# A change to a kernel

A Trainium2 kernel in Tile for eight cores. Each change is traced through the code before it is run; then its result is given, and at the end why.

## The inputs

From the reference program:

~~~python
D_MODEL = 1024
BATCH = 1
SEQ = 512
DEPTH = 1
ATTN_HEADS = 8
ATTN_KV_GROUPS = 2
HEAD_DIM = 64
IDX_HEADS = 4
IDX_DIM = 64
TOPK_MAX = 256
Q_BLOCK = 128
NUM_BUCKETS = 32
MAX_DISTANCE = 128
HGRN_HEADS = 4
HGRN_DIM = 128
HGRN_CHUNK = 64
CONV_W = 512
CONV_K = 3
D_FF = 4 * D_MODEL
ATTN_W = ATTN_HEADS * HEAD_DIM
KV_W = ATTN_KV_GROUPS * HEAD_DIM
HGRN_W = HGRN_HEADS * HGRN_DIM
N_BRANCH = 3
EPS = 1e-6
SPLITS = (ATTN_W, KV_W, KV_W,
          IDX_HEADS * IDX_DIM, IDX_DIM, IDX_HEADS,
          HGRN_W, HGRN_W, HGRN_W, HGRN_W,
          CONV_W, CONV_W, CONV_W,
          N_BRANCH * D_MODEL)
D_IN_PROJ = sum(SPLITS)
kernel_name = "hybrid_dsa_hgrn2_shortconv_block"
_drawn_inputs = setup_float32
def setup_float32(seed: int = 0) -> dict:
    key = jax.random.key(0)
    ks = jax.random.split(key, 16)
    f32 = jnp.float32
    def nrm(k, shape, scale):
        return jax.random.normal(k, shape, f32) * scale
    def gain(k, shape):
        return 1.0 + 0.02 * jax.random.normal(k, shape, f32)
    return {
        'x': nrm(ks[0], (BATCH, SEQ, D_MODEL), 1.0),
        'rel_bias': nrm(ks[1], (NUM_BUCKETS, ATTN_HEADS), 0.5),
        'hgrn_lb': nrm(ks[2], (DEPTH, HGRN_W), 1.0),
        'ln_mix_g': gain(ks[3], (DEPTH, D_MODEL)),
        'w_in': nrm(ks[4], (DEPTH, D_MODEL, D_IN_PROJ), D_MODEL ** -0.5),
        'q_norm_g': gain(ks[5], (DEPTH, HEAD_DIM)),
        'k_norm_g': gain(ks[6], (DEPTH, HEAD_DIM)),
        'hgrn_norm_g': gain(ks[7], (DEPTH, HGRN_DIM)),
        'conv_w': nrm(ks[8], (DEPTH, CONV_K, CONV_W), CONV_K ** -0.5),
        'w_up_attn': nrm(ks[9], (DEPTH, ATTN_W, D_MODEL), ATTN_W ** -0.5),
        'w_up_hgrn': nrm(ks[10], (DEPTH, HGRN_W, D_MODEL), HGRN_W ** -0.5),
        'w_up_conv': nrm(ks[11], (DEPTH, CONV_W, D_MODEL), CONV_W ** -0.5),
        'w_out': nrm(ks[12], (DEPTH, D_MODEL, D_MODEL), D_MODEL ** -0.5),
        'ln_mlp_g': gain(ks[13], (DEPTH, D_MODEL)),
        'w_mlp_up': nrm(ks[14], (DEPTH, D_MODEL, D_FF), D_MODEL ** -0.5),
        'w_mlp_down': nrm(ks[15], (DEPTH, D_FF, D_MODEL), D_FF ** -0.5),
    }
def setup_float32(seed=0):
    import zlib
    import numpy as np
    out = dict(_drawn_inputs(seed))
    spreads = {}
    factors = {'q_norm_g': 8.0, 'k_norm_g': 8.0, 'hgrn_norm_g': 8.0, 'ln_mlp_g': 3.287, 'rel_bias': 5.199}
    for name, (base, spread) in spreads.items():
        noise = np.random.default_rng([zlib.crc32(name.encode()), seed]).standard_normal(out[name].shape)
        drawn = base * np.exp(spread * noise) if base else spread * noise
        out[name] = __import__('jax').numpy.asarray(drawn.astype(out[name].dtype))
    for name, factor in factors.items():
        out[name] = (out[name] * factor).astype(out[name].dtype)
    return out
def setup_inputs():
    return {k: jnp.asarray(v).astype(jnp.bfloat16) for k, v in setup_float32(0).items()}
~~~

## The kernel

This version passes the check below. Parts that the changes do not touch are left out, as marked.

~~~python
import math
import numpy as np
import ml_dtypes
import concourse.bass as bass
from concourse import mybir
BF = mybir.dt.bfloat16
F32 = mybir.dt.float32
AF = mybir.ActivationFunctionType
ALU = mybir.AluOpType
AX = mybir.AxisListType
TAGS = {'z1': 'zA', 'z3': 'zA', 'z2': 'zB', 'lk': 'zB', 'oh': 'o2', 'D': 't10', 'hf': 'cj', 'j2': 'cj',
        'ksq': 'g2a', 'qf': 'g2b', 'qsq': 'g2c', 'ikf': 'g2d', 'tm0': 'g2b', 'tm1': 'g2c', 'tm2': 'g2d',
# ... lines 13 to 19 stand in the diff
ALL8 = ("core_a", "core_b", "hbm")
GRP = [list(range(8))]
def input_shard_spec():
    return {
        "x": (None, ALL8, None),
        "w_up_attn": (None, None, ALL8),
        "w_up_hgrn": (None, None, ALL8),
        "w_up_conv": (None, None, ALL8),
        "w_mlp_up": (None, None, ALL8),
        "w_mlp_down": (None, ALL8, None),
        "conv_w": (None, None, ("core_a", "core_b")),
    }
def _bucket(d):
    d = np.maximum(d, 0)
    df = np.maximum(d, 1).astype(np.float32)
    large = 16 + (np.log(df / np.float32(16)) / np.float32(math.log(8.0)) * np.float32(16)).astype(np.int32)
    large = np.minimum(large, 31)
    return np.where(d < 16, d, large)
def _consts():
    bf = ml_dtypes.bfloat16
    c = {}
    c["ident"] = np.eye(128, dtype=bf)
    j = np.arange(1024)
    oh = np.zeros((33, 1024), dtype=np.float32)
    b = _bucket(511 - j)
    for jj in range(512):
        oh[b[jj], jj] = 1.0
    oh[32, 512:] = 1.0
    c["oh"] = oh.astype(bf)
    q = np.arange(64)
    s = np.arange(256)
    cm = np.zeros((8, 128, 256), dtype=np.float32)
    for r in range(8):
        for hf in range(2):
            t = 64 * r + q
            cm[r, hf * 64:(hf + 1) * 64] = np.where((hf * 256 + s)[None, :] <= t[:, None], 0.0, NEG)
    core = np.zeros((8, 128, 264), dtype=np.float32)
    core[:, :, 0:256] = cm
    core[0::2, :, 256] = NEG
    c["core"] = core.astype(bf)
    rep = np.zeros((128, 128), dtype=np.float32)
    for hf in range(2):
        for i in range(2):
            rep[hf * 64 + q, i * 64 + q] = -NEG
    rv = np.zeros((128, 128), dtype=np.float32)
    for i in range(2):
        rv[i * 64 + 63 - q, i * 64 + q] = 1.0
    m = np.zeros((128, 8, 128), dtype=np.float32)
    i = np.arange(128)
    for l in range(7):
        B = 128 >> l
        same = (i[:, None] // B) == (i[None, :] // B)
        m[:, l, :] = same & ((i[:, None] % B) < B // 2) & ((i[None, :] % B) >= B // 2)
    m[:, 7, :] = np.eye(128)
    pm = np.zeros((128, 2, 128), dtype=np.float32)
    for hf in range(2):
        for h2 in range(2):
            pm[hf * 64 + q, 0, h2 * 64 + q] = 1.0
    pm[q, 1, 64 + q] = 1.0
    pf = pm[:, 0, :].copy()
    sel = np.zeros((128, 4, 64), dtype=np.float32)
    for R in range(8):
        for t in range(4):
            for jj in range(16):
                sel[R * 16 + jj, t, 16 * t + jj] = 1.0
    c["cb"] = np.concatenate([pm.reshape(128, 256), rep, rv, sel.reshape(128, 256), m.reshape(128, 1024)], axis=1).astype(bf)
    eye = np.eye(128, dtype=np.float32)
    c["cf"] = np.concatenate([pf, eye, eye[::-1], np.roll(eye, 64, axis=1)], axis=1)
    return c
def kernel(tc, ins, outs):
    nc = tc.nc
    pid = nc.partition_id()
    grp = pid // 2
# ... lines 93 to 107 stand in the diff
            A.activation(out=out, in_=in_, func=func, **kw)
        def stt(out, in0, scalar, in1, op0, op1, eng=None):
            (eng or V).scalar_tensor_tensor(out=out, in0=in0, scalar=scalar, in1=in1, op0=op0, op1=op1)
        def tt(out, a, b, op, eng=None):
            (eng or V).tensor_tensor(out=out, in0=a, in1=b, op=op)
        def ts(out, a, s1, op0, eng=None, s2=None, op1=None):
            if op1 is None:
                (eng or V).tensor_scalar(out=out, in0=a, scalar1=s1, scalar2=None, op0=op0)
            else:
                (eng or V).tensor_scalar(out=out, in0=a, scalar1=s1, scalar2=s2, op0=op0, op1=op1)
        class Exchange:
            def __init__(self, stream, outs_):
                self.cm = tc.collective(replica_groups=GRP, shared_outs=outs_, sems=len(outs_), stream=stream)
                self.cc = self.cm.__enter__()
                self.free = list(self.cc.sems)
            def send(self, dst, src, **kw):
                recv = self.free.pop(0)
                inc = self.cc.remote_dma_broadcast_einops(dst, src, remote_sem=recv, **kw)
                self.cc.wait_inc(recv, inc, acquire=[dst])
            def close(self):
                self.cm.__exit__(None, None, None)
        W = ins["w_in"][0].rearrange("(a p) d -> p a d", p=128)
        X = ins["x"][0]
        ident = t([128, 128], BF, "ident")
        xc = t([128, 512], BF, "xc")
        g1 = t([128, 512], BF, "g1")
        g2 = t([128, 512], BF, "g2")
        cf = t([128, 4, 128], F32, "cf")
        pairf, identf, antif, swapf = (cf[:, n] for n in range(4))
        widx = t([128, 8, 324], BF, "widx")
        wa = t([128, 8, 768], BF, "wa")
        wh = t([128, 8, 4, 128], BF, "wh")
        rows = t([16, 128], BF, "rows")
        V.memset(rows[:], 0.0)
        negh = t([128, 16], F32, "negh")
        V.memset(negh[:], -0.5)
        tiny = t([128, 16], F32, "tiny")
        act(tiny[:], negh[:], AF.Square)
        for ch in range(2):
            S.dma_start(out=xc[ch * 64:(ch + 1) * 64, :], in_=X[:, ch * 512:(ch + 1) * 512])
        cfv = C["cf"][:].rearrange("p (a b) -> p a b", a=4)
        A.dma_start(out=cf[:, 0:1], in_=cfv[:, 0:1])
        for ch in range(2):
            A.dma_start(out=g1[ch * 64:(ch + 1) * 64, :], in_=ins["ln_mix_g"][0, ch * 512:(ch + 1) * 512].partition_broadcast(64))
        S.dma_start(out=ident[:], in_=C["ident"][:])
        S.dma_start(out=widx[:], in_=W[:, :, 768:1092])
        def load_wh(n):
            S.dma_start(out=wh[:, :, n, :], in_=W[:, :, bass.ds(grp * 128 + (1092 + 512 * n), 128)])
        load_wh(1)
        oh = t([33, 1024], BF, "oh")
        rbx = t([33, 8], BF, "rbx")
        core = t([128, 264], BF, "core")
        V.memset(rbx[32:33, :], NEG)
        S.dma_start(out=oh[:], in_=C["oh"][:])
        S.dma_start(out=rbx[0:32, :], in_=ins["rel_bias"][:, :])
        S.dma_start(out=core[:], in_=C["core"][bass.ds(pid, 1)].rearrange("a p f -> (a p) f"))
        cmask = core[:, 0:256]
        S.dma_start(out=rows[8:11, :], in_=ins["conv_w"][0])
        for n, nm in ((11, "q_norm_g"), (12, "k_norm_g")):
            S.dma_start(out=rows[n:n + 1, :].rearrange("a (b c) -> a b c", b=2), in_=ins[nm][:, :].unsqueeze(1).to_broadcast([1, 2, 64]))
        hrp = t([128, 9, 8, 64], BF, "hrp")
        P.memset(hrp[:, 0], 0.0)
        ika = t([128, 8, 2, 64], BF, "ika")
        kvr = t([128, 8, 4, 64], BF, "kvr")
# ... lines 172 to 179 stand in the diff
            eng.tensor_scalar(out=dst, in0=src, scalar1=inv, scalar2=EPS, op0=ALU.mult, op1=ALU.add)
            tt(dst, dst, negh[0:parts, 0:n], ALU.pow, RP)
        def hx(k):
            return (k % 4) * 2 + k // 4
        ss1 = t([128, 1], F32, "ss1")
        r1 = t([128, 1], F32, "r1")
        j1 = t([128, 512], BF, "j2")
        act(j1[:], xc[:], AF.Square, accum_out=ss1[:])
        pss1 = ps((128, 1))
        mm(pss1[:], pairf, ss1[:])
        rpow(r1[:], pss1[:], 1, inv=1.0 / 1024)
        hf = t([128, 512], F32, "hf32")
        hhi = t([128, 512], BF, "hhi")
        hlo = t([128, 512], BF, "hlo")
        stt(hhi[:], xc[:], r1[:], g1[:], ALU.mult, ALU.mult)
        stt(hf[:], xc[:], r1[:], g1[:], ALU.mult, ALU.mult)
        tt(hlo[:], hf[:], hhi[:], ALU.subtract)
        hTo = t([128, 8, 64], BF, "hTo")
        hTl = t([128, 8, 64], BF, "hTl")
        for n, (src, dst) in enumerate(((hhi, hTo), (hlo, hTl))):
            p = ps((128, 4, 128), BF)
            for j in range(4):
                T.transpose(p[:, j], src[:, j * 128:(j + 1) * 128], ident[:])
            act(dst[:].rearrange("p (a b) c -> p a (b c)", b=2), p[:])
        first.send(hrp[:, 1:9], hTo[:], repeat="R p b f -> S p R b f")
        pik = ps((128, 64))
        for n in range(16):
            k, src = n // 2, (hTo, hTl)[n % 2]
            for i in range(2):
                mm(pik[i * 64:(i + 1) * 64, :], widx[:, k, 256:320], src[:, hx(k), :], n == 0, n == 15)
        ik2 = t([128, 2, 64], BF, "ik2")
        act(ik2[:, 0], pik[:])
        tt(ik2[:, 1], pik[:], ik2[:, 0], ALU.subtract)
        first.send(ika[:], ik2[:], repeat="R p b f -> S p R b f")
        hw = t([128, 5, 8, 64], BF, "hw")
        P.memset(wa[0:1, 0, 512:513], 0.0)
        piq = ps((128, 2, 64))
        for j in range(2):
            for n in range(16):
                k, src = n // 2, (hTo, hTl)[n % 2]
                mm(piq[:, j], widx[:, k, j * 128:(j + 1) * 128], src[:, hx(k), :], n == 0, n == 15)
        piw = ps((128, 4))
        for n in range(16):
            k, src = n // 2, (hTo, hTl)[n % 2]
            for i in range(2):
                mm(piw[i * 64:(i + 1) * 64, :], src[:, hx(k), :], widx[:, k, 320:324], n == 0, n == 15)
# ... lines 226 to 229 left out
        tt(iql[:], piq[:], iqh[:], ALU.subtract)
        act(iw[:], piw[:])
        S.dma_start(out=wa[:, :, 512:768], in_=W[:, :, 512:768])
        S.dma_start(out=hw[:], in_=hrp[:, bass.ds(half * 4, 5)])
        S.dma_start(out=cf[:, 1:4], in_=cfv[:, 1:4])
        S.dma_start(out=wa[:, :, 0:512], in_=W[:, :, 0:512])
# ... lines 236 to 238 left out
        for j in range(2):
            for n, (qq, hl) in enumerate(terms):
                for hf_ in range(2):
                    for i in range(2):
                        r = slice(i * 64, (i + 1) * 64)
                        mm(sc[i][hf_ * 64:(hf_ + 1) * 64, j, :], qq[r, j, :], ika[r, hf_ * 4:(hf_ + 1) * 4, hl, :], n == 0, n == 2)
        rl = [t([128, 2, 256], F32, "rl%d" % i) for i in range(2)]
        s0 = t([128, 256], F32, "s0")
        s0b = t([128, 256], F32, "s0b")
        prev = cmask
        for n in range(4):
            j, i = n // 2, n % 2
            act(rl[i][:, j], sc[i][:, j], AF.Relu)
            dst = (s0, s0b)[n % 2]
            stt(dst[:], rl[i][:, j], iw[:, n:n + 1], prev, ALU.mult, ALU.add)
            prev = dst[:]
        top = t([128, 128], F32, "top")
        wk = t([128, 256], F32, "wk")
        def topk():
            cur = s0b
            for r in range(16):
                V.max(out=top[:, r * 8:(r + 1) * 8], in_=cur[:])
                yield
                if r < 15:
                    V.match_replace(out=wk[:], in_to_replace=top[:, r * 8:(r + 1) * 8], in_values=cur[:], imm_value=-3.0e38)
# ... lines 264 to 266 left out
        def step(n=1):
            for _ in range(n):
                next(rounds, None)
        pz = ps((128, 2, 256))
        for k in range(8):
            mm(pz[:, 0], wh[:, k, 1], hrp[:, 1:5, hx(k), :], k == 0, k == 7)
        cols = t([128, 16], F32, "cols")
        pr2 = ps((128, 16), BF)
        T.transpose(pr2[:], rows[:], ident[0:16, 0:16])
        act(cols[:, 8:16], pr2[:, 8:16])
        gqk = t([128, 1], F32, "gqk")
        stt(gqk[:], cols[:, 11:12], 0.125, cols[:, 12:13], ALU.mult, ALU.mult)
        bvs = t([8, 1024], BF, "bvs")
        for c2 in range(2):
            pb = ps((8, 512))
            mm(pb[:], rbx[:], oh[:, c2 * 512:(c2 + 1) * 512])
            act(bvs[:, c2 * 512:(c2 + 1) * 512], pb[:])
        bvd = dpool.tile([8, 1024], BF, name="bvd")
        A.dma_start(out=bvd[:], in_=bvs[:])
        pkv = ps((128, 256))
        for k in range(8):
            for i in range(2):
                mm(pkv[i * 64:(i + 1) * 64, :], hTo[:, hx(k), :], wa[:, k, 512:768], k == 0, k == 7)
        kvo = t([128, 4, 64], BF, "kvo")
        kf = t([64, 2, 64], F32, "kf")
        kss = t([64, 2], F32, "kss")
        junk = t([64, 64], F32, "junk")
        for g in range(2):
            act(junk[:], pkv[0:64, g * 64:(g + 1) * 64], AF.Square, accum_out=kss[:, g:g + 1])
        act(kf[:].rearrange("p a b -> p (a b)"), pkv[0:64, 0:128])
        act(kvo[:, 2:4].rearrange("p a b -> p (a b)"), pkv[:, 128:256])
        rpow(kss[:], kss[:], 2, 64, inv=1.0 / 64, eng=P)
        kn = t([64, 2, 2, 64], F32, "kn")
# ... lines 300 to 332 stand in the diff
        rep = cb[:, 256:384]
# ... lines 334 to 342 stand in the diff
            src = bass.AP(base.tensor, base.offset + i * 1024, [[1, 64], [2048, 4], [1, 512]])
            S.dma_start(out=bias[i * 64:(i + 1) * 64], in_=src)
        wt = t([128, 8, 3, 128], BF, "wt")
        for n in (1, 2, 0):
# ... lines 347 to 358 stand in the diff
            dv = D[:, l].rearrange("p (n b) -> p n b", b=B)
            h = B // 2
            gm = gv[:, :, h - 1:h].to_broadcast([128, 256 // B, h])
            tt(dv[:, :, 0:h], gm, gv[:, :, 0:h], ALU.subtract, eng)
            if eng is V:
                step()
# ... lines 365 to 420 stand in the diff
                for rr in range(2):
                    mm(pih[rr * 64:(rr + 1) * 64, a], hrp[:, 1 + 2 * a + rr, hx(k), :], wh[:, k, 2], k == 0, k == 7)
        ih = t([128, 2, 128], BF, "ih")
        iv = t([128, 2, 128], BF, "iv")
        act(ih[:], pih[:])
        piw2 = ps((128, 2, 256))
        for a in range(2):
# ... lines 428 to 451 stand in the diff
            for k in range(8):
                mm(p[:, 0:2], wc[:, k, n], hw[:, 0, hx(k), 62:64], k == 0, k == 7)
            for k in range(8):
                mm(p[:, 2:258], wc[:, k, n], hw[:, 1:5, hx(k), :], k == 0, k == 7)
# ... lines 456 to 493 stand in the diff
                    mm(p[:, l4], XK[:, l + 1, c], XQ[:, l + 1, c])
                else:
# ... lines 496 to 561 stand in the diff
            pL = pLs[j]
            mx = pool.tile([128, 1], F32, name="mx%d" % j)
            V.tensor_reduce(out=mx[:], in_=pL[:], axis=AX.X, op=ALU.max, negate=True)
            pes[j] = t([128, 512], BF, "pe%d" % j)
            sms[j] = pool.tile([128, 1], F32, name="sm%d" % j)
            act(pes[j][:], pL[:], AF.Exp, bias=mx[:], accum_out=sms[j][:])
        def norm(j):
            sm = sms[j]
            V.reciprocal(out=sm[:], in_=sm[:])
# ... lines 571 to 642 stand in the diff
            p = ps()
            for _ in range(n):
                mm(p[:], wmu[:, 0, 0:128], wmu[:, 1, :])
        for b in (1, 2):
            p = ps()
            for k in range(4):
                mm(p[:], wu[:, b, k], yr[:, 2 * k:2 * k + 2, b - 1, :], k == 0, k == 3)
            stt(tm[b][:], tau[:, b], 1.0, p[:], ALU.add, ALU.mult)
        tt(tm[1][:], tm[1][:], tm[2][:], ALU.add)
        p = ps()
        for k in range(4):
            mm(p[:], wu[:, 0, k], yar[:, :, k, :], k == 0, k == 3)
        stt(tm[0][:], tau[:, 0], 1.0, p[:], ALU.add, ALU.mult)
# ... lines 656 to 661 stand in the diff
        frs = [t([64, 8, 256], BF, "fr%d" % c) for c in range(4)]
        fin = Exchange("fin", [h2r[:, 0], h2r[:, 1]] + [r[:] for r in rcs] + [f[:] for f in frs])
        px = ps()
        mm(px[:], ident2[:], xc[:], True, False)
        warm(8)
        for k in range(8):
            for ch in range(2):
                mm(px[ch * 64:(ch + 1) * 64, :], mixr[:, k, :], wo[:, k, ch * 512:(ch + 1) * 512], False, k == 7)
        x2 = t([128, 512], F32, "x2")
        x2g = t([128, 512], F32, "x2g")
        j2 = t([128, 512], BF, "j2")
        ss2 = t([128, 1], F32, "ss2")
        act(j2[:], px[:], AF.Square, scale=0.5, accum_out=ss2[:])
        stt(x2g[:], px[:], 0.5, g2[:], ALU.mult, ALU.mult)
        pss = ps((128, 1))
        mm(pss[:], pairf, ss2[:])
        warm(4)
        r2 = t([128, 1], F32, "r2")
        rpow(r2[:], pss[:], 1, inv=1.0 / 1024)
        h2 = t([128, 512], BF, "h2")
        ts(h2[:], x2g[:], r2[:], ALU.mult)
        act(x2[:], px[:], scale=0.5)
        h2T = t([128, 4, 2, 64], BF, "h2T")
        for jj in range(2):
            ph2 = ps((128, 2, 128), BF)
            for j in range(2):
                T.transpose(ph2[:, j], h2[:, (2 * jj + j) * 128:(2 * jj + j + 1) * 128], ident[:])
# ... lines 689 to 691 left out
            else:
                V.tensor_copy(out=dst, in_=ph2[:])
            fin.send(h2r[:, jj], h2T[:, 2 * jj:2 * jj + 2].rearrange("p a b c -> p (a b) c"), repeat="R p b f -> S p R b f")
# ... lines 695 to 697 left out
        for jj in range(2):
            for f in range(4):
                for n in range(4):
                    j, h_ = 2 * jj + n // 2, n % 2
                    mm(pf[f][:], wmu[:, h_ * 4 + j, f * 128:(f + 1) * 128], h2r[:, jj, :, n, :], jj == 0 and n == 0, jj == 1 and n == 3)
        for f in range(4):
            rr = t([128, 512], F32, "rr%d" % (f % 2))
            ts(rr[:], pf[f][:], 0.0, ALU.max)
            act(aT[:, f].rearrange("p (u s j) -> p s u j", u=4, s=8), rr[:].rearrange("p (s u j) -> p s u j", u=4, s=8), AF.Square)
        ov = outs[0][0].rearrange("(r t) c -> t r c", t=64)
        def down_half(c, u2):
            p = ps((128, 2, 256))
            for u in range(2):
                for f in range(4):
                    u4 = u2 * 2 + u
                    mm(p[:, u], aT[:, f, u4 * 128:(u4 + 1) * 128], wmd[:, f, c * 256:(c + 1) * 256], f == 0, f == 3)
# ... lines 714 to 716 left out
            else:
                V.tensor_copy(out=parts[c][:, 2:4], in_=p[:])
                fin.send(rcs[c][:], parts[c][:], rearrange="R (S j) a c -> S (R j) a c")
        def down_first():
            pd = [ps((128, 256)) for _ in range(4)]
            parts[0] = t([128, 4, 256], BF, "part0")
            for f in range(4):
                for u4 in range(4):
                    mm(pd[u4][:], aT[:, f, u4 * 128:(u4 + 1) * 128], wmd[:, f, 0:256], f == 0, f == 3)
            for u4 in range(4):
                if u4 % 2 == 0:
                    act(parts[0][:, u4], pd[u4][:])
                else:
                    V.tensor_copy(out=parts[0][:, u4], in_=pd[u4][:])
            fin.send(rcs[0][:], parts[0][:], rearrange="R (S j) a c -> S (R j) a c")
        parts = {}
        fos = [t([128, 256], BF, "fo%d" % c) for c in range(2)]
        def total(c):
            r = slice((c // 2) * 64, (c // 2 + 1) * 64)
            p = ps((128, 256))
            for u4 in range(4):
                mm(p[r, :], sel[:, u4, :], rcs[c][:, u4, :], u4 == 0, u4 == 3)
            fo = fos[c % 2][r, :]
            tt(fo, p[r, :], x2[r, (c % 2) * 256:(c % 2 + 1) * 256], ALU.add)
            fr = frs[c]
            fin.send(fr[:], fo, repeat="R p f -> S p R f")
            S.dma_start(out=ov[:, :, c * 256:(c + 1) * 256], in_=fr[:])
# ... lines 744 to 755 left out
~~~

## The check

Each version is built for the chip and then run in the instruction-level simulator with its race detector on. The run must end, and the outputs must be finite and agree with the reference within bounds. A version can fail by a data race, a semaphore race, a deadlock, NaN or inf, wrong values, a read of memory that it has not written, or a refusal by the build. The simulator fills memory that was never written with NaN and refuses most reads of bytes that still belong to an earlier tile. Tile gives a tile its slot at its first write; tiles of one tag take their slots in the order in which the code first writes them, while other ready work may be reordered; a deadlock over slots is found when the kernel is built.

## Change 1, to the kernel above

~~~diff
--- before.py
+++ after.py
@@ -13,7 +13,7 @@
         'kn': 't4a', 'yar': 't4a', 'XK': 't4b', 'aT': 't4b', 'E': 't5', 'wc': 't6a', 'wt': 't6b',
         'x2g': 'bvs', 'yhs': 'hg', 'jo': 'th', 'h2': 's0', 'h2T': 'gt', 'mix': 'wk', 'widx': 't5',  'part0': 'hf32', 'part1': 'g2a', 'part2': 'hf32', 'part3': 'g2a',
         'fr0': 't6a', 'fr1': 't6b', 'fr2': 't5', 'fr3': 'XQ', 'rc0': 'rl0', 'rc1': 'rl1', 'rc2': 'lf', 'rc3': 'o2',
-        'wa': 't16', 'wo': 't16', 'MR': 't10', 'yr': 't8c', 'c0': 'ccs1', 'c1': 'ccs2', 'hhi': 'pe0', 'hlo': 'pe1', 'hTl': 'pe2', 'kf': 'k2', 'x2': 'k2',
+        'wa': 't16', 'wo': 't16', 'MR': 't10', 'yr': 't8c', 'u': 'ccs1', 'hhi': 'pe0', 'hlo': 'pe1', 'hTl': 'pe2', 'kf': 'k2', 'x2': 'k2',
         'rr0': 'zA', 'rr1': 'zB', 'wh': 't8c', 'h2r': 't8c'}
 EPS = 1e-6
 NEG = -1e30
@@ -93,15 +93,19 @@
     half = pid % 2
     C = {k: nc.inline_tensor(v, name="c_" + k) for k, v in _consts().items()}
     sb = tc.sbuf_pool(name="sb", bufs=1)
-    pp = tc.psum_pool(name="pp", bufs=8)
+    pp = tc.psum_pool(name="pp", bufs=1)
     dr = tc.tile_pool(name="dr", bufs=1, space=bass.MemoryType.DRAM)
     V, A, P, T, S = nc.vector, nc.scalar, nc.gpsimd, nc.tensor, nc.sync
     RP = nc.gpsimd
     with sb as pool, pp as psum, dr as dpool, tc.manual_schedule():
         def t(shape, dt, name):
             return pool.tile(shape, dt, name=name, tag=TAGS.get(name, name))
-        def ps(shape=(128, 512), dt=F32):
-            return psum.tile(list(shape), dt, name="ps")
+        turn = list(range(8))
+        def ps(shape=(128, 512), dt=F32, b=None):
+            if b is None:
+                b = turn.pop(0)
+                turn.append(b)
+            return psum.tile(list(shape), dt, name="ps", tag="bank%d" % b)
         def mm(out, lhsT, rhs, start=True, stop=True):
             T.matmul(out, lhsT=lhsT, rhs=rhs, start=start, stop=stop)
         def act(out, in_, func=AF.Copy, **kw):
@@ -172,8 +176,7 @@
         first = Exchange("in", [hrp[:, 1:9], ika[:], kvr[:]])
         onesf = t([128, 256], F32, "onesf")
         P.memset(onesf[:], 1.0)
-        selm = t([128, 512], BF, "selm")
-        P.memset(selm[:], 0.0)
+        selm = t([128, 256], BF, "selm")
         qbd = t([128, 4, 128], BF, "qbd")
         P.memset(qbd[:], 0.0)
         def rpow(dst, src, n, parts=128, inv=1.0, eng=V):
@@ -300,33 +303,39 @@
         tt(kn[:], kf[:].unsqueeze(2).to_broadcast([64, 2, 2, 64]), kss[:].unsqueeze(2).unsqueeze(3).to_broadcast([64, 2, 2, 64]), ALU.mult, P)
         for k in range(8):
             mm(pz[:, 1], wh[:, k, 1], hw[:, 1:5, hx(k), :], k == 0, k == 7)
+        pq = ps((64, 512))
+        pqh = ps((128, 256))
+        pk = ps((128, 2, 64))
         z1 = t([128, 512], F32, "z1")
         z2 = t([128, 512], F32, "z2")
         z3 = t([128, 512], F32, "z3")
         lf = t([128, 512], F32, "lf")
-        lk = t([128, 512], F32, "lk")
+        tz = t([128, 512], F32, "tz")
         kk = t([128, 512], BF, "kk")
         pzf = pz[:].rearrange("p a b -> p (a b)")
         act(z1[:], pzf, AF.Abs)
         act(z2[:], z1[:], AF.Exp, scale=-1.0)
-        pk = ps((128, 2, 64))
         for g in range(2):
             T.transpose(pk[:, g], kn[:, g].rearrange("p a b -> p (a b)"), identf[0:64, 0:64])
         act(kvo[:, 0:2], pk[:], scale=gqk[:])
         act(z3[:], z2[:], AF.Ln, bias=1.0)
-        step(8)
+        for k in range(8):
+            mm(pq[:], hTo[:, hx(k), :], wa[:, k, 0:512], k == 0, k == 7)
+        for k in range(8):
+            mm(pqh[:], wh[:, k, 0], hw[:, 1:5, hx(k), :], k == 0, k == 7)
+        step(11)
         stt(lf[:], pzf, 0.0, z3[:], ALU.min, ALU.subtract)
         step()
         G = t([128, 512], F32, "G")
         V.tensor_tensor_scan(out=G[:, 256:512], data0=onesf[:], data1=lf[:, 256:512], initial=0.0, op0=ALU.mult, op1=ALU.add)
         step()
-        tt(lk[:], lf[:], pzf, ALU.subtract)
-        step()
-        act(kk[:], lk[:], AF.Exp)
         first.send(kvr[:], kvo[:], repeat="R p b f -> S p R b f")
         P.memset(wh[0:1, 0, 2, 0:1], 0.0)
         load_wh(2)
         load_wh(3)
+        wc = t([128, 8, 3, 128], BF, "wc")
+        for n in (1, 2, 0):
+            S.dma_start(out=wc[:, :, n, :], in_=W[:, :, bass.ds(grp * 128 + (3140 + 512 * n), 128)])
         cb = t([128, 1792], BF, "cb")
         S.dma_start(out=cb[:], in_=C["cb"][:])
         pairm = cb[:, 0:256].rearrange("p (a b) -> p a b", a=2)
@@ -334,9 +343,6 @@
         rev = cb[:, 384:512]
         sel = cb[:, 512:768].rearrange("p (a b) -> p a b", a=4)
         lmask = cb[:, 768:1792].rearrange("p (a b) -> p a b", a=8)
-        wc = t([128, 8, 3, 128], BF, "wc")
-        for n in (1, 2, 0):
-            S.dma_start(out=wc[:, :, n, :], in_=W[:, :, bass.ds(grp * 128 + (3140 + 512 * n), 128)])
         bias = t([128, 4, 512], BF, "bias")
         for i in range(2):
             base = bvd[:, bass.ds(448 - pid * 64, 64)]
@@ -347,12 +353,30 @@
             S.dma_start(out=wt[:, :, n, :], in_=W[:, :, bass.ds(pid * 128 + (4676 + 1024 * n), 128)])
         gh = t([128, 128], BF, "gh")
         S.dma_start(out=gh[:], in_=ins["hgrn_norm_g"][0].partition_broadcast(128))
+        wu = t([128, 3, 4, 128], BF, "wu")
+        for n, nm in ((1, "w_up_hgrn"), (2, "w_up_conv"), (0, "w_up_attn")):
+            S.dma_start(out=wu[:, n], in_=ins[nm][0].rearrange("(a p) d -> p a d", p=128))
+        for ch in range(2):
+            S.dma_start(out=g2[ch * 64:(ch + 1) * 64, :], in_=ins["ln_mlp_g"][0, ch * 512:(ch + 1) * 512].partition_broadcast(64))
         first.close()
         ident2 = t([128, 128], BF, "ident2")
-        ts(ident2[:], ident[:], 2.0, ALU.mult)
+        P.tensor_scalar(out=ident2[:], in0=ident[:], scalar1=2.0, scalar2=None, op0=ALU.mult)
+        qf = t([64, 512], F32, "qf")
+        qss = t([64, 8], F32, "qss")
+        for g in range(8):
+            act(junk[:], pq[:, g * 64:(g + 1) * 64], AF.Square, accum_out=qss[:, g:g + 1])
+        act(qf[:], pq[:])
+        act(tz[:], pzf, AF.Tanh, scale=0.5)
+        act(kk[:], tz[:], scale=-0.5, bias=0.5)
+        qh = t([128, 256], BF, "qh")
+        act(qh[:], pqh[:])
         D = t([128, 10, 256], F32, "D")
         E = t([128, 10, 256], BF, "E")
+        XK = t([128, 8, 256], BF, "XK")
+        XQ = t([128, 9, 256], BF, "XQ")
         Gw = G[:, 256:512]
+        kkb = kk[:, 256:512].unsqueeze(1)
+        qhb = qh[:].unsqueeze(1)
         def decay(l, eng):
             B = 256 >> l
             gv = Gw.rearrange("p (n b) -> p n b", b=B)
@@ -365,56 +389,15 @@
             tt(dv[:, :, h:B], gv[:, :, h:B], gm, ALU.subtract, eng)
             if eng is V:
                 step()
-        for l in (4, 5, 6, 7):
-            decay(l, P)
-        for l in (0, 1):
-            decay(l, V)
-        act(E[:, 4:8], D[:, 4:8], AF.Exp)
         act(E[:, 8], Gw, AF.Exp)
-        XK = t([128, 8, 256], BF, "XK")
-        XQ = t([128, 9, 256], BF, "XQ")
-        kkb = kk[:, 256:512].unsqueeze(1)
-        tt(XK[:, 4:8], E[:, 4:8], kkb.to_broadcast([128, 4, 256]), ALU.mult, P)
-        pq = ps((64, 512))
-        for k in range(8):
-            mm(pq[:], hTo[:, hx(k), :], wa[:, k, 0:512], k == 0, k == 7)
-        qf = t([64, 512], F32, "qf")
-        act(qf[:], pq[:])
-        for l in (2, 3):
-            decay(l, V)
-        act(E[:, 0:4], D[:, 0:4], AF.Exp)
-        qss = t([64, 8], F32, "qss")
-        for g in range(8):
-            act(junk[:], pq[:, g * 64:(g + 1) * 64], AF.Square, accum_out=qss[:, g:g + 1])
-        wu = t([128, 3, 4, 128], BF, "wu")
-        for n, nm in ((1, "w_up_hgrn"), (2, "w_up_conv"), (0, "w_up_attn")):
-            S.dma_start(out=wu[:, n], in_=ins[nm][0].rearrange("(a p) d -> p a d", p=128))
-        for ch in range(2):
-            S.dma_start(out=g2[ch * 64:(ch + 1) * 64, :], in_=ins["ln_mlp_g"][0, ch * 512:(ch + 1) * 512].partition_broadcast(64))
-        pqh = ps((128, 256))
-        for k in range(8):
-            mm(pqh[:], wh[:, k, 0], hw[:, 1:5, hx(k), :], k == 0, k == 7)
-        qh = t([128, 256], BF, "qh")
-        act(qh[:], pqh[:])
-        wo = t([128, 8, 1024], BF, "wo")
-        wov = ins["w_out"][0].rearrange("(a p) d -> p a d", p=128)
-        S.dma_start(out=wo[:, 0:4], in_=wov[:, 0:4])
+        decay(4, P)
+        decay(5, P)
+        decay(6, V)
+        decay(7, V)
         rpow(qss[:], qss[:], 8, 64, inv=1.0 / 64, eng=P)
         qn = t([64, 8, 64], BF, "qn")
         tt(qn[:], qf[:].rearrange("p (h d) -> p h d", h=8), qss[:].unsqueeze(2).to_broadcast([64, 8, 64]), ALU.mult, P)
-        V.tensor_tensor_scan(out=G[:, 0:256], data0=onesf[:], data1=lf[:, 0:256], initial=0.0, op0=ALU.mult, op1=ALU.add)
-        step(2)
-        qhb = qh[:].unsqueeze(1)
-        flagf = t([128, 1], F32, "flagf")
-        P.tensor_copy(out=flagf[:], in_=core[:, 256:257])
-        tt(D[:, 9], G[:, 255:256].to_broadcast([128, 256]), G[:, 0:256], ALU.subtract, P)
-        kd = t([128, 256], BF, "kd")
-        tt(XK[:, 0:4], E[:, 0:4], kkb.to_broadcast([128, 4, 256]), ALU.mult)
-        step()
-        tt(XQ[:, 0:4], E[:, 0:4], qhb.to_broadcast([128, 4, 256]), ALU.mult)
-        step()
-        tt(XQ[:, 4:9], E[:, 4:9], qhb.to_broadcast([128, 5, 256]), ALU.mult)
-        step(2)
+        act(E[:, 4:8], D[:, 4:8], AF.Exp)
         pih = ps((128, 2, 128))
         for a in range(2):
             for k in range(8):
@@ -428,24 +411,24 @@
             for k in range(8):
                 for rr in range(2):
                     mm(piw2[rr * 64:(rr + 1) * 64, a], hw[:, 1 + 2 * a + rr, hx(k), :], wh[:, k, 2:4].rearrange("p a b -> p (a b)"), k == 0, k == 7)
+        for l in (0, 1):
+            decay(l, V)
+        tt(XK[:, 4:8], E[:, 4:8], kkb.to_broadcast([128, 4, 256]), ALU.mult, P)
+        V.tensor_tensor_scan(out=G[:, 0:256], data0=onesf[:], data1=lf[:, 0:256], initial=0.0, op0=ALU.mult, op1=ALU.add)
+        step()
+        for l in (2, 3):
+            decay(l, V)
+        act(E[:, 0:4], D[:, 0:4], AF.Exp)
         act(iv[:], piw2[:, :, 0:128])
         hg = t([128, 2, 128], F32, "hg")
         act(hg[:], piw2[:, :, 128:256])
-        act(E[:, 9], D[:, 9], AF.Exp, bias=flagf[:])
-        tt(kd[:], kk[:, 0:256], E[:, 9], ALU.mult, P)
-        vb = t([128, 4, 128], BF, "vb")
-        for rr in range(2):
-            r = slice(rr * 64, (rr + 1) * 64)
-            P.tensor_copy(out=vb[r], in_=kvr[r, rr::2, 2:4, :].rearrange("p a b c -> p a (b c)"))
-        pqt = ps((128, 4, 64), BF)
-        for j in range(4):
-            T.transpose(pqt[:, j, :], qn[:, 2 * j:2 * j + 2, :].rearrange("p a b -> p (a b)"), ident[0:64, 0:64])
-        act(qbd[0:64, :, 0:64], pqt[0:64])
-        act(qbd[64:128, :, 64:128], pqt[64:128])
         th = t([128, 2, 128], F32, "th")
         act(th[:], hg[:], AF.Tanh, scale=0.5)
-        sgg = t([128, 2, 128], F32, "sgg")
-        sg = t([128, 2, 128], F32, "sg")
+        flagf = t([128, 1], F32, "flagf")
+        P.tensor_copy(out=flagf[:], in_=core[:, 256:257])
+        tt(D[:, 9], G[:, 255:256].to_broadcast([128, 256]), G[:, 0:256], ALU.subtract, P)
+        kd = t([128, 256], BF, "kd")
+        vb = t([128, 4, 128], BF, "vb")
         pcs = []
         for n in (1, 2):
             p = ps((128, 258))
@@ -456,38 +439,45 @@
             c = t([128, 258], F32, "ccs%d" % n)
             act(c[:], p[:])
             pcs.append(c)
+            if n == 1:
+                act(E[:, 9], D[:, 9], AF.Exp, bias=flagf[:])
+                tt(kd[:], kk[:, 0:256], E[:, 9], ALU.mult, P)
+                for rr in range(2):
+                    r = slice(rr * 64, (rr + 1) * 64)
+                    act(vb[r], kvr[r, rr::2, 2:4, :].rearrange("p a b c -> p a (b c)"))
         pcb = ps((128, 256))
         for k in range(8):
             mm(pcb[:], wc[:, k, 0], hw[:, 1:5, hx(k), :], k == 0, k == 7)
         cbs = t([128, 256], F32, "cbs")
         act(cbs[:], pcb[:])
-        step(6)
-        stt(sg[:], th[:], 1.0, hg[:], ALU.add, ALU.mult)
+        ub = t([128, 258], BF, "ub")
+        tt(ub[:], pcs[0][:], pcs[1][:], ALU.mult, P)
+        wdg = t([128, 3, 128], BF, "wdg")
+        for n in range(3):
+            P.tensor_scalar(out=wdg[:, n], in0=ident[:], scalar1=cols[:, 8 + n:9 + n], scalar2=None, op0=ALU.mult)
+        pqt = ps((128, 4, 64), BF)
+        for j in range(4):
+            T.transpose(pqt[:, j, :], qn[:, 2 * j:2 * j + 2, :].rearrange("p a b -> p (a b)"), ident[0:64, 0:64])
+        act(qbd[0:64, :, 0:64], pqt[0:64])
+        act(qbd[64:128, :, 64:128], pqt[64:128])
+        sgg = t([128, 2, 128], F32, "sgg")
+        sg = t([128, 2, 128], F32, "sg")
+        tt(XQ[:, 4:9], E[:, 4:9], qhb.to_broadcast([128, 5, 256]), ALU.mult)
         step()
-        stt(sgg[:], sg[:], 0.5, gh[:].unsqueeze(1).to_broadcast([128, 2, 128]), ALU.mult, ALU.mult)
-        step(40)
-        yr = t([128, 8, 2, 256], BF, "yr")
-        yar = t([128, 8, 4, 64], BF, "yar")
-        mixr = t([128, 8, 64], BF, "mixr")
-        mid = Exchange("mid", [yr[:], yar[:], mixr[:]])
-        tau = t([128, 3, 512], F32, "tau")
-        pg = {}
-        todo = [(b, k) for b in (1, 2, 0) for k in range(8)]
-        def gates(n):
-            for b, k in todo[:n]:
-                if k == 0:
-                    pg[b] = ps()
-                mm(pg[b][:], wt[:, k, b], hrp[:, 1:9, hx(k), :], k == 0, k == 7)
-                if k == 7:
-                    act(tau[:, b], pg[b][:], AF.Tanh, scale=0.5)
-            del todo[:n]
+        tt(XK[:, 0:4], E[:, 0:4], kkb.to_broadcast([128, 4, 256]), ALU.mult)
+        step()
+        tt(XQ[:, 0:4], E[:, 0:4], qhb.to_broadcast([128, 4, 256]), ALU.mult)
+        step()
+        pLs = [ps(b=n) for n in range(4)]
+        for j in range(4):
+            mm(pLs[j][:], qbd[:, j], kvr[:, :, j // 2, :], True, False)
         MP = t([128, 2, 8, 128], BF, "MP")
         MR = t([128, 4, 4, 128], BF, "MR")
         hb = t([128, 2, 256], BF, "hb")
         lb = t([128, 128], BF, "lb")
         def levels(w, h4):
             c = slice(w * 128, (w + 1) * 128)
-            p = ps((128, 4, 128))
+            p = ps((128, 4, 128), b=4 + w * 2 + h4)
             for l4 in range(4):
                 l = h4 * 4 + l4
                 if l < 7:
@@ -496,66 +486,82 @@
                     mm(p[:, l4], kk[:, 256 + w * 128:384 + w * 128], qh[:, c])
             act(MR[:, w * 2 + h4], p[:])
             tt(MP[:, w, h4 * 4:(h4 + 1) * 4], MR[:, w * 2 + h4], lmask[:, h4 * 4:(h4 + 1) * 4], ALU.mult, P)
-        def state():
-            php = ps((128, 2, 256))
-            for a in range(2):
-                mm(php[:, a], kd[:, a * 128:(a + 1) * 128], XQ[:, 8, :])
-            act(hb[:], php[:])
-            pl = ps((128, 128))
-            mm(pl[:], XK[:, 0, 0:128], XQ[:, 0, 128:256])
-            act(lb[:], pl[:])
-        for w in range(2):
-            for h4 in range(2):
+        for h4 in (1, 0):
+            for w in range(2):
                 levels(w, h4)
-        state()
-        u = t([128, 258], F32, "u")
-        tt(u[:], pcs[0][:], pcs[1][:], ALU.mult, P)
-        c0 = t([128, 256], F32, "c0")
-        c1 = t([128, 256], F32, "c1")
-        c2_ = t([128, 256], F32, "c2_")
+        pst = ps((128, 2, 256), b=4)
+        for a in range(2):
+            mm(pst[:, a], kd[:, a * 128:(a + 1) * 128], XQ[:, 8, :])
+        act(hb[:], pst[:])
+        pst = ps((128, 384), b=5)
+        mm(pst[:, 0:128], XK[:, 0, 0:128], XQ[:, 0, 128:256])
+        act(lb[:], pst[:, 0:128])
+        for n in range(3):
+            mm(pst[:, 128:384], wdg[:, n], ub[:, n:n + 256], n == 0, n == 2)
+        for j in range(4):
+            mm(pLs[j][:], rev, bias[:, j], False, False)
+        stt(sg[:], th[:], 1.0, hg[:], ALU.add, ALU.mult)
+        step()
+        stt(sgg[:], sg[:], 0.5, gh[:].unsqueeze(1).to_broadcast([128, 2, 128]), ALU.mult, ALU.mult)
+        step(40)
         yhc = t([128, 2, 256], BF, "yhc")
-        act(c0[:], u[:, 0:256], scale=cols[:, 8:9])
-        act(c1[:], u[:, 1:257], scale=cols[:, 9:10])
-        act(c2_[:], u[:, 2:258], scale=cols[:, 10:11])
-        tt(c1[:], c1[:], c0[:], ALU.add, P)
-        tt(c2_[:], c2_[:], c1[:], ALU.add, P)
-        tt(yhc[:, 1], cbs[:], c2_[:], ALU.mult, P)
-        pt1 = ps((128, 128))
-        T.transpose(pt1[:], top[:], swapf)
+        yr = t([128, 8, 2, 256], BF, "yr")
+        yar = t([128, 8, 4, 64], BF, "yar")
+        mixr = t([128, 8, 64], BF, "mixr")
+        mid = Exchange("mid", [yr[:], yar[:], mixr[:]])
+        tau = t([128, 3, 512], F32, "tau")
+        pg = {}
+        todo = [(b, k) for b in (1, 2, 0) for k in range(8)]
+        gate_bank = {1: 7, 2: 4, 0: 7}
+        def gates(n):
+            for b, k in todo[:n]:
+                if k == 0:
+                    pg[b] = ps(b=gate_bank[b])
+                mm(pg[b][:], wt[:, k, b], hrp[:, 1:9, hx(k), :], k == 0, k == 7)
+                if k == 7:
+                    act(tau[:, b], pg[b][:], AF.Tanh, scale=0.5)
+            del todo[:n]
+        pm = ps((128, 512), b=6)
+        T.transpose(pm[:, 0:128], top[:], swapf)
         tsw = t([128, 128], F32, "tsw")
-        V.tensor_copy(out=tsw[:], in_=pt1[:])
-        pt2 = ps((128, 128))
-        T.transpose(pt2[:], tsw[:], antif)
-        pLs = []
-        for j in range(4):
-            pL = ps()
-            pLs.append(pL)
-            mm(pL[:], qbd[:, j], kvr[:, :, j // 2, :], True, False)
-            mm(pL[:], rev, bias[:, j], False, False)
+        V.tensor_copy(out=tsw[:], in_=pm[:, 0:128])
+        T.transpose(pm[:, 128:256], tsw[:], antif)
         jk = t([128, 128], F32, "jk")
         thr = t([128, 1], F32, "thr")
-        tt(jk[:], pt2[:], top[:], ALU.max)
+        tt(jk[:], pm[:, 128:256], top[:], ALU.max)
         V.tensor_reduce(out=thr[:], in_=jk[:], axis=AX.X, op=ALU.min)
-        gt = t([128, 256], F32, "gt")
-        eq = t([128, 256], F32, "eq")
+        gt = t([128, 256], BF, "ltb")
+        eq = t([128, 256], BF, "eq")
         cnt = t([128, 2], F32, "cnt")
+        V.tensor_scalar(out=eq[:], in0=s0b[:], scalar1=thr[:], scalar2=None, op0=ALU.is_equal, op1=ALU.add, accum_out=cnt[:, 1:2])
         V.tensor_scalar(out=gt[:], in0=s0b[:], scalar1=thr[:], scalar2=None, op0=ALU.is_gt, op1=ALU.add, accum_out=cnt[:, 0:1])
-        V.tensor_scalar(out=eq[:], in0=s0b[:], scalar1=thr[:], scalar2=None, op0=ALU.is_equal, op1=ALU.add, accum_out=cnt[:, 1:2])
         cntb = t([128, 2], BF, "cntb")
         V.tensor_copy(out=cntb[:], in_=cnt[:])
-        pn = ps((128, 1))
-        mm(pn[:], pairm[:, 0, :], cntb[:, 0:1], True, False)
-        mm(pn[:], pairm[:, 1, :], cntb[:, 1:2], False, True)
         gates(4)
-        tr = t([128, 256], F32, "tr")
+        mm(pm[:, 256:257], pairm[:, 0, :], cntb[:, 0:1], True, False)
+        mm(pm[:, 256:257], pairm[:, 1, :], cntb[:, 1:2], False, True)
+        tr = t([128, 256], BF, "tr")
         V.tensor_tensor_scan(out=tr[:], data0=onesf[:], data1=eq[:], initial=0.0, op0=ALU.mult, op1=ALU.add)
         nd = t([128, 1], F32, "nd")
-        ts(nd[:], pn[:], -1.0, ALU.mult, None, 128.0, ALU.add)
-        se = t([128, 256], F32, "se")
+        act(nd[:], pm[:, 256:257], scale=-1.0, bias=128.0)
+        tt(yhc[:, 1], cbs[:], pst[:, 128:384], ALU.mult)
+        se = t([128, 256], BF, "se")
         stt(se[:], tr[:], nd[:], eq[:], ALU.is_le, ALU.mult)
-        for hf_ in range(2):
-            r = slice(hf_ * 64, (hf_ + 1) * 64)
-            stt(selm[r, hf_ * 256:(hf_ + 1) * 256], gt[r, :], -1.0, se[r, :], ALU.add, ALU.add)
+        stt(selm[:], gt[:], -1.0, se[:], ALU.add, ALU.add)
+        oss = t([128, 2], F32, "oss")
+        yh = t([128, 2, 128], BF, "yh")
+        jo = t([128, 2, 128], F32, "jo")
+        pov = ps((128, 2, 128), b=5)
+        for w in range(2):
+            lst = [(MP[:, w, l], iv[:, w]) for l in range(8)]
+            lst += [(hb[:, a, w * 128:(w + 1) * 128], ih[:, a]) for a in range(2)]
+            if w == 1:
+                lst.append((lb[:], iv[:, 0]))
+            for n, (l_, r_) in enumerate(lst):
+                mm(pov[:, w], l_, r_, n == 0, n == len(lst) - 1)
+        for w in range(2):
+            act(jo[:, w], pov[:, w], AF.Square, accum_out=oss[:, w:w + 1])
+        rpow(oss[:], oss[:], 2, inv=1.0 / 128, eng=P)
         yat = t([128, 4, 64], BF, "yat")
         dgs, pes, sms, pbs = {}, {}, {}, {}
         def smax(j):
@@ -571,72 +577,61 @@
             dgs[j] = t([128, 128], BF, "dgs%d" % j)
             ts(dgs[j][:], ident[:], sm[:], ALU.mult)
         def probs(j):
-            pT = ps((128, 4, 128))
+            pT = ps((128, 4, 128), b=j)
             for c in range(4):
                 mm(pT[:, c], pes[j][:, c * 128:(c + 1) * 128], dgs[j][:])
-            pbs[j] = t([128, 4, 128], BF, "pb%d" % (j % 2))
-            if j % 2 == 0:
-                act(pbs[j][:], pT[:])
-            else:
-                V.tensor_copy(out=pbs[j][:], in_=pT[:])
+            pbs[j] = t([128, 4, 128], BF, "pb%d" % j)
+            return pT
         def values(j):
             g = j // 2
             for c in range(4):
                 for i in range(2):
                     mm(pyT[i * 64:(i + 1) * 64, j, :], vb[:, c, g * 64:(g + 1) * 64], pbs[j][:, c, i * 64:(i + 1) * 64], c == 0, c == 3)
-        oss = t([128, 2], F32, "oss")
-        yh = t([128, 2, 128], BF, "yh")
-        jo = t([128, 2, 128], F32, "jo")
-        pov = ps((128, 2, 128))
-        for w in range(2):
-            lst = [(MP[:, w, l], iv[:, w]) for l in range(8)]
-            lst += [(hb[:, a, w * 128:(w + 1) * 128], ih[:, a]) for a in range(2)]
-            if w == 1:
-                lst.append((lb[:], iv[:, 0]))
-            for n, (l_, r_) in enumerate(lst):
-                mm(pov[:, w], l_, r_, n == 0, n == len(lst) - 1)
-        for w in range(2):
-            act(jo[:, w], pov[:, w], AF.Square, accum_out=oss[:, w:w + 1])
-        rpow(oss[:], oss[:], 2, inv=1.0 / 128, eng=P)
-        yhs = t([128, 2, 128], F32, "yhs")
         for j in range(4):
-            mm(pLs[j][:], rep, selm[:], False, True)
+            for hf_ in range(2):
+                r = slice(hf_ * 64, (hf_ + 1) * 64)
+                mm(pLs[j][:, hf_ * 256:(hf_ + 1) * 256], rep[r], selm[r, :], False, True)
         smax(0)
         smax(1)
+        for w in range(2):
+            stt(yh[:, w], pov[:, w], oss[:, w:w + 1], sgg[:, w], ALU.mult, ALU.mult)
+        smax(2)
         gates(4)
-        norm(0)
-        smax(2)
-        probs(0)
-        for w in range(2):
-            act(yhs[:, w], pov[:, w], scale=oss[:, w:w + 1])
-        tt(yh[:], yhs[:], sgg[:], ALU.mult, P)
-        norm(1)
-        smax(3)
-        probs(1)
-        pyT = ps((128, 4, 64))
-        values(0)
-        norm(2)
-        probs(2)
-        pyt = ps((128, 256), BF)
+        pyt = ps((128, 256), BF, b=6)
         for w in range(2):
             T.transpose(pyt[:, w * 128:(w + 1) * 128], yh[:, w], ident[:])
         act(yhc[:, 0], pyt[:])
         mid.send(yr[:], yhc[:], repeat="R p b f -> S p R b f")
+        wo = t([128, 8, 1024], BF, "wo")
+        wov = ins["w_out"][0].rearrange("(a p) d -> p a d", p=128)
+        P.memset(wo[0:1, 0, 0:1], 0.0)
+        S.dma_start(out=wo[:, 0:4], in_=wov[:, 0:4])
+        norm(0)
+        p0 = probs(0)
+        V.tensor_copy(out=pbs[0][:], in_=p0[:])
+        smax(3)
+        norm(1)
+        p1 = probs(1)
+        act(pbs[1][:], p1[:])
+        pyT = ps((128, 4, 64), b=5)
+        values(0)
+        norm(2)
+        p2 = probs(2)
+        V.tensor_copy(out=pbs[2][:], in_=p2[:])
         values(1)
         norm(3)
-        gates(2)
-        probs(3)
+        p3 = probs(3)
+        act(pbs[3][:, 0:2], p3[:, 0:2])
+        V.tensor_copy(out=pbs[3][:, 2:4], in_=p3[:, 2:4])
         values(2)
-        gates(2)
         values(3)
         act(yat[:], pyT[:])
         mid.send(yar[:], yat[:], repeat="R p b f -> S p R b f")
         wmu = t([128, 8, 512], BF, "wmu")
         P.memset(wo[0:1, 4, 0:1], 0.0)
+        P.memset(wmu[0:1, 0, 0:1], 0.0)
         S.dma_start(out=wo[:, 4:8], in_=wov[:, 4:8])
         S.dma_start(out=wmu[:], in_=ins["w_mlp_up"][0].rearrange("(a p) d -> p a d", p=128))
-        wmd = t([128, 4, 1024], BF, "wmd")
-        S.dma_start(out=wmd[:], in_=ins["w_mlp_down"][0].rearrange("(a p) d -> p a d", p=128))
         gates(24)
         tm = [t([128, 512], F32, "tm%d" % b) for b in range(3)]
         def warm(n):
@@ -656,6 +651,9 @@
         mix = t([128, 512], BF, "mix")
         tt(mix[:], tm[0][:], tm[1][:], ALU.add)
         mid.send(mixr[:], mix[:], rearrange="R p (S t) -> S p R t")
+        wmd = t([128, 4, 1024], BF, "wmd")
+        P.memset(wmd[0:1, 0, 0:1], 0.0)
+        S.dma_start(out=wmd[:], in_=ins["w_mlp_down"][0].rearrange("(a p) d -> p a d", p=128))
         mid.close()
         h2r = t([128, 2, 8, 4, 64], BF, "h2r")
         rcs = [t([128, 4, 256], BF, "rc%d" % c) for c in range(4)]
~~~

### Trace

1. Hunks in diff order.
 - TAGS: `u` takes `ccs1`; `c0`, `c1` lose their entries.
 - PSUM pool: `bufs=1`, tags `bank0` to `bank7`, chosen by `turn` or by `b=`.
 - `selm`: [128,512] with memset becomes [128,256] without.
 - `pq`, `pqh`, `pk` move up; `kk` comes from `tz` (Tanh) instead of `lk`.
 - `wc`, `wu`, `g2` loads move up; `ident2` goes to GpSimd.
 - `decay` is reordered; `qf`, `qss`, `qh` are earlier; `wo` is later.
 - `vb` goes to ScalarE; new `ub` and `wdg`; the conv becomes matmuls.
 - `pLs` take banks 0–3, `levels` 4–7, `pst` 4 then 5, gates 7/4/7, `pm` 6, `pov` 5.
 - `gt` (tag `ltb`), `eq`, `tr`, `se` become bf16.
 - `selm` is one stt; `rep` matmuls are split over `hf_`.
 - `probs` uses bank j, `pb0` to `pb3`; `pyt` uses 6, `pyT` 5.
 - `wmu`, `wmd`, `wo` get memsets before their loads.

2. Does the fixed rotation make a bank wait on a later read? Counting: `pss1` 0, transposes 1 and 2, `pik` 3, `piq` 4, `piw` 5. The allocation of `sc` is left out; two tiles there give 6 and 7. Then `pz` 0, `pr2` 1, `pb` 2 and 3, `pkv` 4, `pq` 5, `pqh` 6, `pk` 7, `pih` 0, `piw2` 1, conv pair 2 and 3, `pcb` 4, `pqt` 5. For `pih` in 0, the last `pz` reader is `act(tz[:], pzf, ...)`, written earlier. For `pqt` in 5, `pq` was read by the `qss` loop and `act(qf...)`, both earlier. Each tile's first write follows its predecessor's last read in program order, so these close.

3. The explicit banks. `pLs` 0–3 follow `ih`, `iv`/`hg` and the two `ccs` reads. `levels` takes 5, 7, 4, 6 in order; previous holders `pqt`, `pk`, `pcb`, `pqh` are read above. `pst` in 4 follows the `MR` copy of bank 4, and the second `pst` in 5 the copy of bank 5. `pm` in 6 follows `levels(1,0)`. Gates: the first two `gates(4)` finish b=1 in bank 7 with its tanh; b=2 uses 4 after `hb`; b=0 returns to 7. `pov` in 5 follows `tt(yhc[:, 1], cbs[:], pst[:, 128:384], ...)`, whose operands need only earlier work. `probs(j)` follows `smax(j)`; `pyT` in 5 follows both `yh` stts. The tail rotation resumes at 6, whose `pyt` has been copied. No cycle appears.

4. Are accumulation groups broken inside shared tiles? `pm` holds two transposes and then a two-matmul group at column 256; its start comes last, and clearing bits leaves data. Second `pst`: `lb` is copied, then three conv matmuls accumulate at 128:384. Each `pLs[j]` opens with True and continues False with nothing else starting in its bank. Sound.

5. Are the new values equal? Before, `kk = exp(logsig(z) − z) = sigmoid(−z)`; now `0.5 − 0.5·tanh(z/2)`, the same. The conv: `wdg[:, n]` is a diagonal of `cols[:, 8+n]`, times `ub[:, n:n+256]`, matching the old taps. Counts in bf16 `tr` reach at most 256, which bf16 holds exactly. `nd = 128 − pm`, unchanged.

6. Who writes the moved names? `qf`, `qss`, `qh` are written before `rpow(qss)`, `qn` and `qhb` use. `E[:, 4:8]` follows `decay` 4–7 and precedes `XK[:, 4:8]`; `E[:, 0:4]` follows levels 0–3; `G[:, 0:256]` precedes `D[:, 9]`; `D` is finished before `MR` takes `t10`. All 128×256 of `selm` is written by one stt, so the lost memset leaves no unwritten byte. `top` is complete after `step(40)`.

7. Operands and space. GpSimd `ub`, `wdg`, `ident2` read only SBUF; `vb` on ScalarE reads SBUF. Additions `tz` 2048, `ub` 516, `wdg` 768, two more `pb` 2048, `ltb` 512 stand against removals of about 4 KiB (`selm`, `u`, `c2_`, halved `eq`/`tr`/`se`); net growth is under 2 KiB and the total cannot be formed.

8. The split mask matmul: `mm(pLs[j][:, hf_ * 256:(hf_ + 1) * 256], rep[r], selm[r, :], False, True)` with `r` = 0:64, then 64:128. Algebra: `rep` row hf·64+q hits columns i·64+q, and the old zeros in `selm` kept each half apart, so the split gives the same sums. Which part of the array runs each? hf_=0 contracts partitions 0–63, row tile (0,0); hf_=1 contracts 64–127, row tile (64,0). Both output 128 partitions in one bank, columns 0:256 and 256:512: for j=0 bank 0, j=1 bank 1, j=3 bank 3.

9. Does anything order that pair? They are adjacent TensorE instructions with no wait between. The Trainium skill's TensorE page states that matmuls on different row groups run concurrently, starting about 4 ns apart; a 256-column matmul streams for over 100 ns, so the writes overlap. The PSUM page of the Trainium skill states that two TensorE writes from different row tiles of one tiling mode into one bank × quadrant raise the collision, disjoint bytes being no defence across accessors, and that software must order them. Tile gives two TensorE instructions only queue order, which does not cover row tiles.

10. Does an older line share this shape? The index scores use row slices `i*64` too, but write `sc[i]`, one PSUM tile per row slice; `pik` and `pkv` split output partitions, which are column tiles. The old mask matmul used all 128 rows. So the row-tile pair in one bank is new, on all four `pLs`.

11. Weighing: slots, values and operands close. The `rep[r]` pair is unordered on every schedule, since the two stand side by side on the queue for each j. The forecast is a PSUM bank conflict between the two half-row matmuls into `pLs[0]`, reported as a race; the remaining doubt is whether the detector models row tiles.

Verdict before the run: it fails with a data race (chance of passing: 22 in 100).

### Result

The version failed with a data race.

~~~text
concourse.bass_interp.WorkerRaceCondition: Worker process crashed during simulation: 1 (exit code 1), 2 (exit code 1), 3 (exit code 1), 4 (exit code 1), 5 (exit code 1), 6 (exit code 1), 7 (exit code 1), 8 (exit code 1)
Worker 1 raised bass_rust.PsumBankConflict: PSUM bank conflict (core 0): PE WRITE(ps_688) and the earlier PE WRITE(ps_688) both use PSUM bank 0, partitions 0-31, and nothing orders them: the earlier instruction is PE instruction #695 and engine PE is only synchronized with PE instructions through #651. PSUM collision: two Tensor Engine matmuls from different row tiles (stationary operands at SBUF partitions 0 and 64, tiling mode 64x128) write the same PSUM bank quadrant (partitions 0-127 and 0-127) without ordering. The PE array runs different row tiles of one tiling mode concurrently; on trn2 [cut]
Prior Instruction I-815 :  PE Matmult wait:S[DVE_88]>=75 out=[dt.float32@ps_688_set:[[512, 128], [1, 256]]] in=[dt.bfloat16@selm_152_set:[[256, 64], [1, 256]], dt.bfloat16@cb_459_set+256:[[1792, 64], [1, 128]]] start_tensor_calc=False stop_tensor_calc=True tile_size=(64, 128) tile_position=(0, 0) ldweights=False  layer=timed_kernel
Current Instruction I-816 :  PE Matmult out=[dt.float32@ps_688_set+256:[[512, 128], [1, 256]]] in=[dt.bfloat16@selm_152_set+16384:[[256, 64], [1, 256]], dt.bfloat16@cb_459_set+114944:[[1792, 64], [1, 128]]] start_tensor_calc=False stop_tensor_calc=True tile_size=(64, 128) tile_position=(64, 0) ldweights=False  update:S[PE_88]+=2 layer=timed_kernel
Prior Instruction Traceback:
File "kernel.py", line 593, in kernel
mm(pLs[j][:, hf_ * 256:(hf_ + 1) * 256], rep[r], selm[r, :], False, True)
File "kernel.py", line 110, in mm
T.matmul(out, lhsT=lhsT, rhs=rhs, start=start, stop=stop)
~~~

## Trying a fix

Steps 8 and 9 found it. Instructions I-815 and I-816 are the `hf_` 0 and 1 matmuls of one `pLs[j]`, tile positions (0, 0) and (64, 0), both writing bank 0. A repair must give both the full 128 rows while `selm` stays 256 wide.

~~~diff
--- before.py
+++ after.py
@@ -15,5 +15,5 @@
         'fr0': 't6a', 'fr1': 't6b', 'fr2': 't5', 'fr3': 'XQ', 'rc0': 'rl0', 'rc1': 'rl1', 'rc2': 'lf', 'rc3': 'o2',
         'wa': 't16', 'wo': 't16', 'MR': 't10', 'yr': 't8c', 'u': 'ccs1', 'hhi': 'pe0', 'hlo': 'pe1', 'hTl': 'pe2', 'kf': 'k2', 'x2': 'k2',
-        'rr0': 'zA', 'rr1': 'zB', 'wh': 't8c', 'h2r': 't8c'}
+        'rr0': 'zA', 'rr1': 'zB', 'wh': 't8c', 'h2r': 't8c', 'rpm': 'g1'}
 EPS = 1e-6
 NEG = -1e30
@@ -461,4 +461,9 @@
         act(qbd[0:64, :, 0:64], pqt[0:64])
         act(qbd[64:128, :, 64:128], pqt[64:128])
+        rpm = t([128, 2, 128], BF, "rpm")
+        P.memset(rpm[:], 0.0)
+        for hf_ in range(2):
+            r = slice(hf_ * 64, (hf_ + 1) * 64)
+            act(rpm[r, hf_], rep[r])
         sgg = t([128, 2, 128], F32, "sgg")
         sg = t([128, 2, 128], F32, "sg")
@@ -590,6 +595,5 @@
         for j in range(4):
             for hf_ in range(2):
-                r = slice(hf_ * 64, (hf_ + 1) * 64)
-                mm(pLs[j][:, hf_ * 256:(hf_ + 1) * 256], rep[r], selm[r, :], False, True)
+                mm(pLs[j][:, hf_ * 256:(hf_ + 1) * 256], rpm[:, hf_], selm[:], False, True)
         smax(0)
         smax(1)
~~~

Both matmuls now contract 128 partitions, so no two row tiles share a bank, on any `pLs[j]`. The zero rows meet `selm` values of -1 or 0 and add nothing, so the sums stay. The two stationary matrices take 512 bytes in the 1024-byte slot of `g1`, last read, as printed, before `hlo`, so no space is added. The risks are a left-out reader of `g1` and a later fault in the reordered tail, which the first stop hid. Chance of passing: 76 in 100.

The patched version stopped with an error in the simulator.

~~~text
concourse.bass_interp.WorkerFailure: Worker process crashed during simulation: 1 (exit code 1), 3 (exit code 1), 4 (exit code 1), 5 (exit code 1), 8 (exit code 1)
Worker 1 raised RuntimeError: I-820: start=False matmul into ps_692 outside an open accumulation group in that PSUM bank (none started, already stopped, or the data belongs to another group): missing start=True?
(The other workers' errors are in this exception's `raised`, and on stderr.)
~~~

### A second try, on top of the first

The first fault is gone: no bank conflict is reported, and the stop shown now was hidden behind it. I-820 is a `start=False` matmul whose bank has no open group. For each `pLs[j]` the `qbd` matmul opens the group over all 512 columns with True, False; the `rev` matmul continues it with False, False. Change 1 then replaced one closing matmul by two, and kept `False, True` on both: the `hf_` 0 half stops the group, and the `hf_` 1 half continues a stopped one. That fits the message's "already stopped"; ps_692 is likely `pLs[0]`. Both halves belong to one group, so only the last may stop it. A start on the second half would instead discard its scores and bias. The other printed split groups, in `pm`, `pst` and `pov`, start and stop once each.

~~~diff
--- before.py
+++ after.py
@@ -595,5 +595,5 @@
         for j in range(4):
             for hf_ in range(2):
-                mm(pLs[j][:, hf_ * 256:(hf_ + 1) * 256], rpm[:, hf_], selm[:], False, True)
+                mm(pLs[j][:, hf_ * 256:(hf_ + 1) * 256], rpm[:, hf_], selm[:], False, hf_ == 1)
         smax(0)
         smax(1)
~~~

Each `pLs[j]` now has one group: opened by `qbd`, continued by `rev` and the first half, stopped by the second half before `smax(j)` reads it. Nothing else starts in banks 0 to 3 between. No tile or byte is added, and the sums do not depend on the stop flag. If groups were closed by column, the first half would stay open, but then the last run would not have stopped here. The later code, softmax to output, has yet to run. Chance of passing: 80 in 100.

The patched version passed the check.

The pass confirms both repairs together; the patched version was not run on a chip. The first try removes the race, since no two row tiles write the bank of any `pLs[j]` any more. The second changes only a stop flag, which by the PSUM page's measurements has no observable effect on hardware: it meets the simulator's rule and leaves the arithmetic as it was. Together they give up the 64-row contraction and add a memset and two ScalarE copies. "A repair must give both the full 128 rows" is too strong: a wait between the halves would also order them. `px` is a printed split group too, stopped twice, on different partitions. That no left-out line reads `g1` was a guess.

## Why change 1 failed

The rule is in the Trainium skill's PSUM page: different row tiles may not access one PSUM bank at the same time, and software must order them. Before the change every matmul into `pLs[j]`, with `qbd`, `rev` and `rep`, contracted all 128 rows, so there was no second row tile.

On a chip the same page measured such a pair as error 1004 at four or more fp32 columns per matmul, and these have 256.

The second fault falls under the simulator's own rule: in this kernel a `start=False` matmul needs a group still open in its bank. The single closing matmul met it.

The trace in hindsight. The forecast was right on the first fault. Steps 8 and 9 decided it, and the result settles step 11's doubt: the detector models row tiles. Step 4 called the groups sound from their starts alone. It did not look at the two stops that the split puts into each `pLs[j]`, which is the fault that the first try uncovered. Step 7's bound holds: its listed additions come to 5892 bytes and the printed removals to 4104, a net of 1788. Step 2 rested on a guess of two tiles for the left-out `sc`.

To carry over. When a matmul is split along its contraction partitions, check whether the pieces start at different SBUF partitions and write the same PSUM bank and quadrant; disjoint columns and queue order do not separate row tiles. Then check that only the last piece stops the accumulation group.
